# A change to a kernel

A Trainium2 kernel in raw Bass. Each change is traced through the code before it is run; then its result is given, and at the end why.

## The inputs

From the reference program:

~~~python
D_MODEL = 1024
BATCH = 1
SEQ = 512
DEPTH = 2
GRID_W = 64
CTX_LEN = 256
N_MIXERS = 2
D_FF = 4 * D_MODEL
N_MOD = 6
NORM_EPS = 1e-6
MLA_HEADS = 8
MLA_NOPE = 128
MLA_ROPE = 64
MLA_V = 128
MLA_Q_RANK = 384
MLA_KV_RANK = 256
ROPE_BASE = 10000.0
Q_BLOCK = 128
GLA_HEADS = 4
GLA_DK = D_MODEL // 2 // GLA_HEADS
GLA_DV = D_MODEL // GLA_HEADS
GLA_GATE_RANK = 16
GLA_TAU = 16.0
GLA_CHUNK = 64
N_MIXERS_2 = 4
DN_ALPHA = (2.0 * DEPTH) ** 0.25
DN_BETA = (8.0 * DEPTH) ** -0.25
LN_EPS = 1e-5
GDN_HEADS = 8
GDN_DK = D_MODEL // GDN_HEADS
GDN_DV = D_MODEL // GDN_HEADS
GDN_CONV = 4
GDN_CHUNK = 64
RET_HEADS = 4
RET_DK = D_MODEL // RET_HEADS
RET_DV = 2 * D_MODEL // RET_HEADS
RET_CHUNK = 128
RET_ROPE_BASE = 10000.0
GMLP_CHUNK = 128
GMLP_WIDTH = 2 * D_MODEL
GMLP_GROUPS = 8
SB_HEADS = 16
SB_DH = D_MODEL // SB_HEADS
SB_BLOCK = 128
FFN_HIDDEN = ((8 * D_MODEL // 3 + 255) // 256) * 256
FFN_CONV = 3
F32 = jnp.float32
_drawn_inputs = setup_inputs
def setup_inputs(seed=0):
    out = dict(first_inputs(seed))
    for name, value in second_inputs(seed + 1).items():
        if name != "x":
            out[name + "_2"] = value
    return out
def setup_inputs(seed=0):
    import zlib
    import numpy as np
    out = dict(_drawn_inputs(seed))
    spreads = {}
    factors = {'mla_g_q': 8.0,
     'mla_g_kv': 5.35,
     'gla_b_gate': 3.069,
     'gla_g_o': 51.139,
     'cond_b_2': 34.928,
     'ada_b_2': 4.539,
     'ffn_conv_b_2': 8.0,
     'gdn_norm_w_2': 21.352}
    for name, (base, spread) in spreads.items():
        noise = np.random.default_rng([zlib.crc32(name.encode()), seed]).standard_normal(out[name].shape)
        drawn = base * np.exp(spread * noise) if base else spread * noise
        out[name] = jnp.asarray(drawn.astype(out[name].dtype))
    for name, factor in factors.items():
        out[name] = (out[name] * factor).astype(out[name].dtype)
    return out
~~~

## The kernel

This version passes the check below. Parts that the changes do not touch are left out, as marked.

~~~python
import numpy as np
import concourse.bass as bass
from concourse import mybir
from contextlib import ExitStack
ACT = mybir.ActivationFunctionType
ALU = mybir.AluOpType
F32 = mybir.dt.float32
F32R = mybir.dt.float32r
U32 = mybir.dt.uint32
XY = mybir.AxisListType.XY
P = 128
D = 1024
DB = D // P
CTX, SEQ = 256, 512
T = CTX + SEQ
# ... lines 16 to 18 left out
HID = 2816
HIDB = HID // P
MLA_H, NOPE, ROPE, Q_RANK, KV_RANK = 8, 128, 64, 384, 256
# ... lines 22 to 25 left out
QT, KT = T // P, T // P
LT = SEQ // P
LEVELS = [1, 2, 4, 8, 16, 32, 64]
VEC = {}
# ... lines 30 to 61 left out
GROUP0, UNIT0, GROUPS, UNITS, SPLIT0 = {}, {}, {}, {}, {}
# ... lines 63 to 76 left out
MOD_N = 512
MOD_CHUNKS = 6 * D // MOD_N
# ... lines 79 to 89 left out
NORMS = {}
# ... lines 91 to 96 left out
    NORMS[_s] = (_k, _b, _n)
    _b += _n
ADDED = ("y0", "y1", "y0m", "y1m")
class Steps:
    def __init__(self, eng, sem):
        self.eng, self.sem, self.n, self.it, self.per, self.local = eng, sem, 0, None, 0, 0
    def did(self, ins):
        ins.then_inc(self.sem, 1)
        if self.it is None:
            self.n += 1
        else:
            self.local += 1
    def settle(self, but=0):
        v = self.n - but if self.it is None else self.it * self.per + (self.n + self.local - but)
        self.eng.wait_ge(self.sem, v)
    def enter(self, it, per):
        self.it, self.per, self.local = it, per, 0
    def leave(self, iterations):
        assert self.local == self.per, (self.local, self.per)
        self.n, self.it = self.n + iterations * self.per, None
def first_and_second_block(nc, A, out):
    ctx = ExitStack()
    with ctx:
        def sb(name, shape, dt=F32):
            return ctx.enter_context(nc.sbuf_tensor(name, shape, dt))
        def sem(name):
            return ctx.enter_context(nc.semaphore(name))
# ... lines 124 to 129 left out
        xT = sb("xT", [P, DB, T])
        base_tab = sb("base_tab", [P, 2 * P])
        ident, ones = base_tab[:, 0:P], base_tab[:, P:2 * P]
# ... lines 133 to 136 left out
        dcol = sb("dcol", [P, 4, 4, DB, 2])
        ln_col = sb("ln_col", [P, 3, 2, DB])
        eps = sb("eps", [P, 2])
        sq = sb("sq", [P, 2, T])
        rstd = sb("rstd", [P, T])
# ... lines 142 to 172 left out
        sc = ctx.enter_context(nc.psum_tensor("sc", [P, 2, 2, 512], F32))
        at = [0]
# ... lines 175 to 186 left out
        at[0] = 0
        o_tok = carve(LT, D)
        at[0] = 0
        split_parts = carve(3, DB, T)
        y_mlp = carve(DB, T)
        relu = sq
        at[0] = 0
        y_mla = carve(DB, T)
        at[0] = 0
        y_gla = carve(DB, SEQ)
        at[0] = 0
        hid2 = carve(HIDB, SEQ)
        at[0] = 2 * HIDB * SEQ
# ... lines 200 to 202 left out
        at[0] = 0
# ... lines 204 to 220 left out
        at[0] = 0
# ... lines 222 to 231 left out
        at[0] = at_q
        g_kEt = carve(2, 5 * P)
        at[0] = at_S
# ... lines 235 to 240 left out
        at[0] = 3 * DB * T
# ... lines 242 to 249 left out
        at[0] = G_OUT_AT
        g_out = carve(DB, SEQ)
        at[0] = 0
# ... lines 253 to 273 left out
        at[0] = D_OUT_AT
        d_out = carve(GDN_H, SEQ)
        at[0] = 0
# ... lines 277 to 314 left out
        acc_ready = sem("acc_ready")
# ... lines 316 to 321 left out
        ada_done, mod_ready = sem("ada_done"), sem("mod_ready")
        mod_loaded = [sem(f"mod_loaded{s}") for s in range(max(MOD_SLOTS))]
        mod_used = [sem(f"mod_used{s}") for s in range(max(MOD_SLOTS))]
        mod_summed = sem("mod_summed")
# ... lines 326 to 328 left out
        n_sq, n_used = sem("n_sq"), sem("n_used")
        n_std = sem("n_std")
# ... lines 331 to 336 stand in the diff
        p_inv = sem("p_inv")
        relu_free = sem("relu_free")
# ... lines 339 to 357 left out
        def unit(stage, j):
            return acc[:, (UNIT0[stage] + j) % 2]
# ... lines 360 to 373 left out
        def parts(s, k, n):
# ... lines 375 to 394 left out
        def finished(eng, stage, it, j):
            eng.wait_ge(acc_ready, UNIT0[stage] + j + 1 + it * UNITS[stage])
        def emptied(eng, stage, it, j):
            u = UNIT0[stage] + j
            eng.wait_ge(acc_free[u % 2], u // 2 + 1 + it * (UNITS[stage] // 2))
        def claim(eng, stage, it, j):
            u = UNIT0[stage] + j
            if u >= 2:
# ... lines 403 to 408 stand in the diff
            t, r, _ = VEC[name]
            return cols[:, t, r + i:r + i + 1]
        def vec(name, i, n):
            t, r, _ = VEC[name]
            return cols[:, t, r + i:r + i + n]
        def dyncol(name, i):
            t, r, _ = VEC[name]
# ... lines 416 to 418 left out
        def level(l, e, it, heads=12):
# ... lines 420 to 422 left out
        def piece(phase, it, p, by=1):
# ... lines 424 to 428 left out
        def loop_piece(it, p, by=1):
# ... lines 430 to 447 left out
        def _(sp):
# ... lines 449 to 457 left out
            def blocks(w):
# ... lines 459 to 523 left out
            def ffn(i):
# ... lines 525 to 528 left out
                wv, nk = blocks(A["ffn_down_2"][i]), HIDB // 2
# ... lines 530 to 548 left out
        def _(pool):
# ... lines 550 to 552 left out
            for p in range(FIRST_PIECES):
                i, k = divmod(p, DB)
                pool.wait_ge(mod_used[p % FIRST_SLOTS], first_piece(p))
                pool.dma_start(first_w[p % FIRST_SLOTS],
                               w[:, k, 2 * D + i * MOD_N:2 * D + (i + 1) * MOD_N]).then_inc(mod_loaded[p % FIRST_SLOTS], 16)
            with pool.Fori(0, MLA_H // 2) as it:
                for p in range(FIRST_LOOP):
                    s = p % FIRST_SLOTS
                    pool.wait_ge(mod_used[s], loop_piece(it, p))
                    if p < DB:
                        pool.dma_start(first_w[s], w[:, p, bass.ds(it * MOD_N + (2 * D + FIRST_CHUNKS * MOD_N), MOD_N)]).then_inc(mod_loaded[s], 16)
                    else:
                        k = 2 * (p - DB)
# ... lines 566 to 571 stand in the diff
                with pool.Fori(0, MOD_CHUNKS // per) as it:
                    for p in range(MOD_PIECES[phase]):
                        i, k = divmod(p, DB)
                        s = p % MOD_SLOTS[phase]
                        pool.wait_ge(mod_used[s], piece(phase, it, p))
                        pool.dma_start(mod_w[s], w[:, k, bass.ds(it * (per * MOD_N) + i * MOD_N, MOD_N)]).then_inc(mod_loaded[s], 16)
        @block.tensor
        def _(pe):
            def group(stage, it, j, k, n):
# ... lines 581 to 590 left out
            def block_ready(k, after):
                if after is not None:
                    pe.wait_ge(h_ready, after + k + 1)
# ... lines 594 to 603 left out
            def square_sum(name, n, blocks=None):
                _, b0, nb = NORMS[name]
                for b in blocks or range(nb):
                    pe.wait_ge(n_sq, b0 + b + 1)
                    s = sq[:, (b0 + b) % 2]
                    if n == T:
                        for h in range(2):
                            last = pe.matmul(sc[:, 0, h, 0:HALF], ones, s[:, h * HALF:(h + 1) * HALF],
                                             start=b == 0, stop=b == nb - 1)
                    else:
                        last = pe.matmul(sc[:, 0, 0, 0:n], ones, s[:, 0:n], start=b == 0, stop=b == nb - 1)
                    last.then_inc(n_used, 1)
            def added_sum(name, n, begins=False):
                _, b0, nb = NORMS[name]
                for i, (done, count) in enumerate(((n_used, b0 + nb - 1), (n_sq, b0 + nb))):
                    pe.wait_ge(done, count)
                    if n == T:
                        for h in range(2):
                            begun[0], begins = begins, False
                            last = mm(sc[:, 0, h, 0:HALF], ones, sq[:, i, h * HALF:(h + 1) * HALF], i == 0, i == 1)
# ... lines 624 to 634 stand in the diff
            n = vec_rows[0]
            pe.transpose(acc[:, 1, 1, 0:n], vrow[0:n, 0, :], ident[0:n, 0:n]).then_inc(first_turned, 1)
# ... lines 637 to 682 left out
            def mod_sum(phase, it, i, nv):
                p, per = i * DB + DB - 1, MOD_N // P
                pe.wait_ge(mod_used[p % MOD_SLOTS[phase]], piece(phase, it, p) + 1)
                for m in range(per):
                    for v in range(nv):
                        c = MOD_AT + (i * per + m) * nv + v
                        last = pe.matmul(mod_psum[:, bass.ds(it * (MOD_PIECES[phase] // DB * per * nv) + c, 1)],
                                         mod_acc[:, i % 2, v, m * P:(m + 1) * P], ones[:, 0:1], start=True, stop=True)
                last.then_inc(mod_summed, 1)
# ... lines 692 to 716 left out
            with pe.Fori(0, MLA_H // 2) as it:
# ... lines 718 to 752 left out
                def turn(n):
                    nk = 2 if n % QT < 2 else KT
# ... lines 755 to 760 left out
                def weigh(n):
                    e, nk = n // QT, 2 if n % QT < 2 else KT
# ... lines 763 to 793 left out
                        last = mm(o, w[a][:, k, m:m + rows], b, start and i == 0, stop and i == 2)
                return last
# ... lines 796 to 803 stand in the diff
                        for v in range(2):
                            claim(pe, stage, 0, v)
                        for v, k in turns(nk):
# ... lines 807 to 815 left out
                    if j % per == 0:
                        w = split_group(stage, 0, j // per, nk, per * P)
                    claim(pe, stage, 0, j)
                    for k in range(nk):
                        if j == 0:
# ... lines 821 to 828 stand in the diff
            def input_split(k, before):
                pe.wait_ge(x_split, before + k + 1)
# ... lines 831 to 991 left out
            for j in range(2):
                claim(pe, "gdn_gate", 0, j)
                linear(unit("gdn_gate", j), w_ab, 8 * j, seq_h, SEQ, DB, rows=GDN_H,
                       after=32 if j == 0 else None).then_inc(acc_ready, 1)
# ... lines 996 to 1019 left out
            def gdn_pair(it, final):
# ... lines 1021 to 1133 left out
                for e in range(2):
                    last = pe.matmul(unit(S, 27)[:, e, :], ones, sq[:, e, 0:SEQ], start=True, stop=True)
                last.then_inc(acc_ready, 1)
# ... lines 1137 to 1143 stand in the diff
                    for j in range(2):
                        w = split_group(up, it, j, DB, 256)
# ... lines 1146 to 1155 left out
                        for b in range(2):
                            if i == 0 and b == 1:
                                mod_sum(2, it, 0, 1)
                            for k in range(DB):
                                if b == 0 and k == DB // 2:
                                    second_half(up, it, j)
# ... lines 1162 to 1171 stand in the diff
                            if k % nk == nk // 2:
                                second_half(S, it, g)
                            if j == 0 and k % 2 == 0:
                                pe.wait_ge(h2_split, HIDB // 2 * i + k // 2 + 1)
# ... lines 1176 to 1188 stand in the diff
                    w = split_group(S, it, j, DB, 256)
                    claim(pe, S, it, u)
# ... lines 1191 to 1240 left out
                for b in range(4):
                    last = pe.matmul(unit(S, 10)[:, 0, :], ones, r_o[:, b, :], start=b == 0, stop=b == 3)
                last.then_inc(acc_ready, 1)
                claim(pe, S, it, 11)
                for b in range(4):
# ... lines 1246 to 1257 stand in the diff
                    pe.wait_ge(o_moved, t - 1)
                for b in range(DB):
                    last = pe.transpose(flat(sc[:, t % 2])[:, b * P:(b + 1) * P],
                                        xT[:, b, CTX + t * P:CTX + (t + 1) * P], ident)
                last.then_inc(o_turned, 1)
        @block.scalar
        def _(act):
# ... lines 1265 to 1269 left out
            def squares(name, src, n, ready=None):
                _, b0, nb = NORMS[name]
                for b in range(nb):
                    if ready is not None:
                        ready(b)
                    if name in ADDED:
                        act.wait_ge(n_used, b0 + (b if b != 1 else 0))
                    elif b0 + b >= 2:
                        act.wait_ge(n_used, b0 + b - 1)
                    f(squared(name, b)[:, 0:n], src(b), ACT.Square).then_inc(n_sq, 1)
            def deviation(name, n, width, e=0):
                k, b0, nb = NORMS[name]
                act.wait_ge(n_used, b0 + nb)
                i, o = (sc[:, 0, :, 0:HALF], halves(rstd)) if n == T else (sc[:, 0, 0, 0:n], rstd[:, 0:n])
                st.did(f(o, i, ACT.Ln, scale=1.0 / width, bias=eps[:, e:e + 1]))
                st.settle()
                f(o, o, ACT.Exp, scale=-0.5).then_inc(n_std, 1)
# ... lines 1287 to 1292 left out
            def affine(l, q, n, mul0, split=False):
                for b in range(DB):
                    act.wait_ge(n_mul, mul0 + b + 1)
                    if n == T:
                        f(hT[:, b, 0:CTX], hT[:, b, 0:CTX], ACT.Identity, scale=dcol[:, l, q, b, 1:2],
                          bias=mod[:, l, 24 * (q // 2) + b, 1:2])
                    f(hT[:, b, CTX:T], hT[:, b, CTX:T], ACT.Identity, scale=dcol[:, l, q, b, 0:1],
                      bias=mod[:, l, 24 * (q // 2) + b, 0:1]).then_inc(h_ready, 1)
                    if split:
                        high_input(n, b, mul0)
            def modulate(l, q, x0):
                for b in range(DB):
                    act.wait_ge(x_ready, x0 + b + 1)
                    f(hT[:, b, CTX:T], xT[:, b, CTX:T], ACT.Identity, scale=dcol[:, l, q, b, 0:1],
                      bias=mod[:, l, 24 * (q // 2) + b, 0:1]).then_inc(h_ready, 1)
            def modulate_normed(i, mul0, h0, holes):
                for b in range(DB):
                    act.wait_ge(n_mul, mul0 + b + 1)
                    f(hT[:, b, CTX:T], xT[:, b, CTX:T], ACT.Identity, scale=ln_col[:, i, 0, b:b + 1],
                      bias=ln_col[:, i, 1, b:b + 1]).then_inc(h_ready, 1)
                    high_input(SEQ, b, h0, holes)
            def layer_norm_out(l, i, mul0):
                for b in range(DB):
                    act.wait_ge(n_mul, mul0 + b + 1)
                    f(xT[:, b, CTX:T], xT[:, b, CTX:T], ACT.Identity, scale=col("ln_g_2", (2 * l + i) * DB + b),
                      bias=col("ln_b_2", (2 * l + i) * DB + b)).then_inc(x_ready, 1)
            def x_at(b0, seq=False):
                return lambda b: act.wait_ge(x_ready, b0 + b + 1)
            def y_at(stage):
                def at(b):
# ... lines 1323 to 1353 left out
            scale = (NOPE + ROPE) ** -0.5
            S = "mla_pair"
            with act.Fori(0, MLA_H // 2) as it:
                def turned(n):
                    nk = 2 if n % QT < 2 else KT
# ... lines 1359 to 1365 left out
                for n in range(2 * QT):
# ... lines 1367 to 1371 left out
                    f(o, i, ACT.Exp, bias=small[:, n % 2, 1:2], scale=scale,
                      accum_out=small[:, n % 2, 2:3]).then_inc(p_exp, 1)
                    if n:
                        turned(n - 1)
# ... lines 1376 to 1393 stand in the diff
                    hi = x_lo[:, b, :] if stage == "mla_out" else x[0][2]
                    f(hi, src[b], ACT.Copy).then_inc(o_high, 1)
            def mlp(i, n):
                S = f"mlp{i}"
                def quarter(it, final):
                    for u in range(16):
                        if u % 2 == 0 and u < 14:
                            high_weights(S, it, u // 2 + 1)
                        elif u == 14 and not final:
                            high_weights(S, it + 1, 0)
                        if u < 8:
                            finished(act, S, it, u)
                            act.wait_ge(relu_free, it * 8 + (32 * i + u + 1))
                            r = relu[:, u % 2, 0:n]
                            if n == T:
                                free(f(halves(r), unit(S, u)[:, :, 0:HALF], ACT.Relu), S, u)
                            else:
                                free(f(r, unit(S, u)[:, 0, 0:n], ACT.Relu), S, u)
                            emptied(act, S, it, u)
                            f(r, r, ACT.Square).then_inc(hid_square, 1)
                            act.wait_ge(hid_square, it * 8 + (32 * i + u + 1))
                            f(hid_hi[:, u, 0:n], r, ACT.Copy).then_inc(hid_high, 1)
# ... lines 1416 to 1429 left out
            x_seq = lambda b: xT[:, b, CTX:T]
# ... lines 1431 to 1512 left out
            per = 5
# ... lines 1514 to 1555 left out
            with act.Fori(0, GDN_H // 2) as it:
# ... lines 1557 to 1578 left out
                for j, y in ((1, d_U), (2, d_Y)):
                    emptied(act, S, it, j)
                    f(y, y, ACT.Exp, scale=-0.5).then_inc(d_len, 1)
# ... lines 1582 to 1584 left out
                f(d_ET, d_ET, ACT.Exp).then_inc(d_exp, 1)
# ... lines 1586 to 1591 left out
                for l in range(1, 7):
# ... lines 1593 to 1595 left out
                    if l == 2:
                        finished(act, S, it, 9)
                        f(d_v, d_gcR, ACT.Exp).then_inc(d_exp, 1)
# ... lines 1599 to 1605 left out
                f(sq[:, :, 0:SEQ], d_o, ACT.Square).then_inc(d_sq, 1)
                finished(act, S, it, 27)
# ... lines 1608 to 1616 stand in the diff
                    high_weights(up, it, 1)
                    finished(act, up, it, 0)
                    act.wait_ge(f_conv, it * 1 + (HIDB // 2 * i + i + 1))
                    free(f(gpad[:, :, 2:SEQ + 2], unit(up, 0), ACT.Copy), up, 0)
                    act.wait_ge(f_conv, it * 1 + (HIDB // 2 * i + i + 2))
# ... lines 1622 to 1627 left out
                    f(hid2_hi[:, bass.ds(it * 2, 2), :], hid2[:, bass.ds(it * 2, 2), :], ACT.Copy).then_inc(h2_high, 1)
# ... lines 1629 to 1631 left out
                pair(HIDB // 2 - 1, True)
                functions(LN_EXP)
            act.wait_ge(d_done, GDN_H // 2 + 1)
# ... lines 1635 to 1650 stand in the diff
            S = "ret_head"
            def ret_head(it, final):
                for i in range(2):
                    high_weights(S, it, 1 + i)
# ... lines 1655 to 1670 left out
                for b in range(4):
# ... lines 1672 to 1675 left out
                    f(r_sqr[:, b, :], r_o[:, b, :], ACT.Square).then_inc(r_sq, 1)
# ... lines 1677 to 1679 left out
                f(rstd[:, 0:SEQ], rstd[:, 0:SEQ], ACT.Exp, scale=-0.5).then_inc(r_dev, 1)
            with act.Fori(0, RET_H - 1) as it:
                ret_head(it, False)
            ret_head(RET_H - 1, True)
            act.wait_ge(r_done, RET_H + 1)
            out_highs("ret_out", [r_out[:, b, :] for b in range(2 * DB)])
# ... lines 1686 to 1699 stand in the diff
            st = Steps(dve, dve_step)
            tt, ts, stt, cp = dve.tensor_tensor, dve.tensor_scalar, dve.scalar_tensor_tensor, dve.tensor_copy
            MUL, ADD, SUB, MIN, MAX = ALU.mult, ALU.add, ALU.subtract, ALU.min, ALU.max
            def deviation_of(name):
                k, _, _ = NORMS[name]
                dve.wait_ge(n_std, k + 1)
            def add_square(name, b, n):
                _, b0, _ = NORMS[name]
                dve.wait_ge(n_sq, b0 + b + 1)
                if b > 1:
                    dve.wait_ge(n_used, b0 + b)
                tt(sq[:, 0, 0:n], sq[:, 0, 0:n], sq[:, 1, 0:n], ADD).then_inc(n_used, 1 if b > 1 else 2)
            def over_deviation(out, n, x0=None, holes=False):
                for b in range(DB):
                    tt(out[:, b, T - n:T], xT[:, b, T - n:T], rstd[:, 0:n], MUL).then_inc(n_mul, 1)
                    if x0 is not None and b >= 2:
                        low_input(n, b - 2, x0, holes)
                if x0 is not None:
                    low_input(n, DB - 2, x0, holes)
                    low_input(n, DB - 1, x0, holes)
# ... lines 1720 to 1753 left out
            def modulation(l, i0, i1, nv, src=None):
# ... lines 1755 to 1779 left out
            def mod_piece(phase, it, p, vs):
                i, k = divmod(p, DB)
                s = p % MOD_SLOTS[phase]
                if k == 0:
                    dve.wait_ge(mod_summed, MOD_CHUNKS * phase + max(i - (i > 0), 0) + 1 + it * (MOD_PIECES[phase] // DB))
                else:
                    dve.wait_ge(mod_used[(p - 1) % MOD_SLOTS[phase]], piece(phase, it, p - 1) + 1)
                dve.wait_ge(mod_loaded[s], piece(phase, it, p, 16))
                for j, v in enumerate(vs):
                    a = mod_acc[:, i % 2, j, :]
                    if k == 0:
                        ins = ts(a, mod_w[s], cs[:, k, v:v + 1], None, MUL)
                    else:
                        ins = stt(a, mod_w[s], cs[:, k, v:v + 1], a, MUL, ADD)
                ins.then_inc(mod_used[s], 1)
# ... lines 1795 to 1802 left out
            def between(p):
# ... lines 1804 to 1870 left out
            scale = (NOPE + ROPE) ** -0.5
# ... lines 1872 to 1919 left out
            def out_lows(stage, src):
                for b in range(len(src)):
# ... lines 1922 to 1924 left out
                    tt(lo, src[b], hi.bitcast(F32), SUB).then_inc(o_split, 1)
# ... lines 1926 to 1937 left out
            def split_weights(stage, it, j):
                s = (GROUP0[stage] + j) % 2
                n = half_cols(stage, j)
                for h in range(2):
                    c = slice(h * n, (h + 1) * n)
                    dve.wait_ge(w_high, half_group(stage, it, j, h))
                    tt(w_lo[s][:, c], wring[s][:, c], w_hi[s][:, c].bitcast(F32), SUB).then_inc(w_split, 1)
            def low_input(n, b, x0, holes=False):
                dve.wait_ge(x_high, x0 + b + 1)
                if holes:
                    tt(in_two(x_lo[:, b, CTX:T]), in_two(hT[:, b, CTX:T]), x_hole(b).bitcast(F32), SUB).then_inc(x_split, 1)
                    return
                hi = x_hi[:, b, :] if n == T else x_hi_seq[:, b, :]
                tt(x_lo[:, b, T - n:T], hT[:, b, T - n:T], hi.bitcast(F32), SUB).then_inc(x_split, 1)
# ... lines 1952 to 1957 stand in the diff
                            mod_piece(i, it, 2 * u, ((0, 1), (2,))[i])
                        if u % 2 == 0 and u < 14:
                            split_weights(S, it, u // 2 + 1)
                        elif u == 14 and not last:
                            split_weights(S, it + 1, 0)
                        if u < 8:
                            dve.wait_ge(hid_high, it * 8 + (32 * i + u + 1))
                            tt(hid_lo[:, u, 0:n], relu[:, u % 2, 0:n], hid_hi[:, u, 0:n].bitcast(F32),
                               SUB).then_inc(relu_free, 1)
                        else:
                            finished(dve, S, it, u)
                            if n == T:
                                y = halves(y_mlp[:, u - 8, :])
                                ins = tt(y, y, unit(S, u)[:, :, 0:HALF], ADD)
                            else:
                                y = y_mlp[:, u - 8, 0:n]
                                ins = tt(y, y, unit(S, u)[:, 0, 0:n], ADD)
                            free(ins, S, u)
                            for b in {13: (1, 2, 3, 4), 14: (5, 6)}.get(u, ()) if last else ():
                                add_square(f"y{i}m", b, n)
                        if 2 * u < MOD_PIECES[i]:
                            mod_piece(i, it, 2 * u + 1, ((0, 1), (2,))[i])
# ... lines 1980 to 1982 left out
                dve.wait_ge(mod_summed, 1 + MOD_CHUNKS * (i + 1))
                modulation(i + 1, 0, 6, 2 - i)
                dve.wait_ge(mod_ready, 3 + i)
            split_weights("mla_out", 0, 0)
            out_lows("mla_out", [attn[:, b, :] for b in range(MLA_H)])
# ... lines 1988 to 1994 stand in the diff
            for j in range(2):
                split_weights("gla_head", 0, j)
            dve.wait_ge(gate1_high, 1)
            tt(gate1_lo[:, :, :], gate1, gate1_hi[:, :, :].bitcast(F32), SUB).then_inc(gate1_split, 1)
# ... lines 1999 to 2109 left out
            per = 18
# ... lines 2111 to 2118 left out
            split_weights("gla_out", 0, 0)
            out_lows("gla_out", [g_out[:, b, :] for b in range(DB)])
# ... lines 2121 to 2127 stand in the diff
            residual("y1m", SEQ, 1, 3, y_mlp[:, :, 0:SEQ])
            finished(dve, "gdn_gate", 0, 0)
# ... lines 2130 to 2137 left out
            dve.tensor_tensor_scan(d_row[:, 1, :], keep128[0:GDN_H, :], rstd[0:GDN_H, 0:SEQ], 0.0, MUL, ADD).then_inc(d_rows, 1)
# ... lines 2139 to 2146 left out
            tt(d_col[:, 3], gl, d_col[:, 1], SUB).then_inc(d_glr, 1)
# ... lines 2148 to 2157 left out
            with dve.Fori(0, GDN_H // 2) as it:
# ... lines 2159 to 2271 left out
                dve.wait_ge(d_len, it * 3 + 3)
                st.did(stt(d_o, d_o, col("gdn_norm_w", 0), d_Y, MUL, MUL))
# ... lines 2274 to 2340 stand in the diff
                    def pieces(p0):
                        for p in range(p0, p0 + 4 if i == 0 else p0):
                            mod_piece(2, it, p, (2,))
# ... lines 2344 to 2364 left out
                    dve.wait_ge(f_silu, it * 1 + (HIDB // 2 * i + 1))
# ... lines 2366 to 2368 left out
                    dve.wait_ge(h2_high, it * 1 + (HIDB // 2 * i + 1))
                    tt(wide_lo[:, bass.ds(it * 2, 2), :], h, hid2_hi[:, bass.ds(it * 2, 2), :].bitcast(F32), SUB).then_inc(h2_split, 1)
# ... lines 2371 to 2373 left out
                st.leave(HIDB // 2 - 1)
                pair(HIDB // 2 - 1, True)
# ... lines 2376 to 2389 stand in the diff
            tcos, tsin = r_tab[:, 0, :], r_tab[:, 1, :]
            S = "ret_head"
            def ret_head(it, final):
                for i in range(2):
# ... lines 2394 to 2403 left out
                    tt(ob, ob, r_tmp[:, 1, :], ADD).then_inc(r_rotd, 1)
# ... lines 2405 to 2440 left out
            with dve.Fori(0, RET_H - 1) as it:
                st.enter(it, 9)
                ret_head(it, False)
            st.leave(RET_H - 1)
# ... lines 2445 to 2456 stand in the diff
                cp(o_tok[:, t, :], flat(sc[:, t % 2])).then_inc(o_moved, 1)
def tables():
# ... lines 2459 to 2479 left out
    last = np.zeros((P, P), f)
# ... lines 2481 to 2497 left out
def kernel(**inputs):
# ... lines 2499 to 2506 left out
    for name, a in given.items():
        arrays[f"in_{name}"] = a
        A[name] = nc.dram_tensor(f"in_{name}", a.shape, _mybir.dt.from_np(a.dtype), kind="ExternalInput").ap()
# ... lines 2510 to 2513 left out
~~~

## The check

Each version is built for the chip and then run in the instruction-level simulator with its race detector on. The run must end, and the outputs must be finite and agree with the reference within bounds. A version can fail by a data race, a semaphore race, a deadlock, NaN or inf, wrong values, a read of memory that it has not written, or a refusal by the build. The simulator fills memory that was never written with NaN and refuses most reads of bytes that still belong to an earlier tile.

## Change 1, to the kernel above

~~~diff
--- before.py
+++ after.py
@@ -331,6 +331,8 @@
         n_mul, h_ready = sem("n_mul"), sem("h_ready")
         n_mean, n_cent = sem("n_mean"), sem("n_cent")
         x_added = sem("x_added")
+        d_squared, n_var = sem("d_squared"), sem("n_var")
+        y_cleared = sem("y_cleared")
         lat_ready, krope_ready = sem("lat_ready"), sem("krope_ready")
         qrope_ready, s_ready = sem("qrope_ready"), sem("s_ready")
         p_max, p_exp, p_ready = sem("p_max"), sem("p_exp"), sem("p_ready")
@@ -403,6 +405,10 @@
                 eng.wait_ge(acc_free[u % 2], u // 2 + it * (UNITS[stage] // 2))
         def free(ins, stage, j):
             ins.then_inc(acc_free[(UNIT0[stage] + j) % 2], 1)
+        sums = sq.rearrange("p a n -> p (a n)")[:, 0:3 * SEQ].rearrange("p (a n) -> p a n", a=3)
+        x_total, sq_total = sums[:, 0, :], sums[:, 1, :]
+        def ln_square(b):
+            return sums[:, 2, :] if b % 2 == 0 else rstd[:, 0:SEQ]
         def squared(name, b):
             return sq[:, min(b, 1)] if name in ADDED else sq[:, (NORMS[name][1] + b) % 2]
         def col(name, i):
@@ -566,6 +572,9 @@
                         pool.dma_start(first_w[s].rearrange("p (k n) -> p k n", k=2),
                                        cw[:, k:k + 2, bass.ds(it * 256, 256)]).then_inc(mod_loaded[s], 16)
             for phase, ready in enumerate((16, 32, 40)):
+                if phase < 2:
+                    pool.wait_ge(acc_ready, UNIT0[("mla_out", "gla_out")[phase]] + DB)
+                    pool.memset(y_mlp[:, :, 0:(T, SEQ)[phase]], 0.0).then_inc(y_cleared, 1)
                 w = A["ada_w" if phase == 0 else "ada_w_2"][(phase + 1) % 2].rearrange("(k p) n -> p k n", p=P)
                 pool.wait_ge(n_mul, ready)
                 per = MOD_PIECES[phase] // DB
@@ -624,11 +633,20 @@
                     else:
                         last = pe.matmul(sc[:, 0, 0, 0:n], ones, sq[:, i, 0:n], start=i == 0, stop=i == 1)
                 last.then_inc(n_used, 1)
-            def mean_sum(stage, i):
-                pe.wait_ge(x_added, i + 1)
-                pe.matmul(sc[:, 0, 1, :], ones, sq[:, 0, 0:SEQ], start=True, stop=False)
+            def first_mean(i):
+                pe.wait_ge(x_added, 2 * i + 1)
+                pe.matmul(sc[:, 0, 1, :], ones, x_total, start=True, stop=True).then_inc(n_mean, 1)
+            def begin_sums(name, i):
+                pe.wait_ge(n_cent, DB * (i + 1))
+                pe.wait_ge(x_added, 2 * i + 2)
+                pe.matmul(sc[:, 0, 1, :], ones, x_total, start=True, stop=False)
+                pe.wait_ge(n_used, NORMS[name][1] + DB - 1)
+                pe.matmul(sc[:, 0, 0, :], ones, sq_total, start=True, stop=False)
+            def end_sums(name, stage, i):
                 emptied(pe, stage, *divmod(DB - 1, UNITS[stage]))
                 pe.matmul(sc[:, 0, 1, :], ones, xT[:, DB - 1, CTX:T], start=False, stop=True).then_inc(n_mean, 1)
+                pe.wait_ge(n_sq, NORMS[name][1] + DB)
+                pe.matmul(sc[:, 0, 0, :], ones, ln_square(DB - 1), start=False, stop=True).then_inc(n_used, 1)
             seq_h = lambda k: hT[:, k, CTX:T]
             all_h = lambda k: hT[:, k, :]
             pe.wait_ge(first_in, 16 * (1 + len(first_sources)))
@@ -796,8 +814,10 @@
             def turns(nk):
                 together = [(v, k) for k in range(nk - 2) for v in range(2)]
                 return together + [(v, k) for v in range(2) for k in range(nk - 2, nk)]
-            def out_proj(stage, nk, per, squares=None):
+            def out_proj(stage, nk, per, squares=None, norm=None):
                 for j in range(8):
+                    if norm and j == 3:
+                        first_mean(norm[1])
                     if per == 2 and j == 0:
                         w = split_group(stage, 0, 0, nk, per * P)
                         begun[0] = stage != "gla_out"
@@ -821,8 +841,12 @@
                             pe.wait_ge(o_split, OUT0[stage] + k + 1)
                         if j % per == 0 and k == nk // 2:
                             second_half(stage, 0, j // per)
+                        if norm and j == DB - 1 and k == nk - 2:
+                            begin_sums(*norm)
                         last = split_product(unit(stage, j), w, (j % per) * P, k, out_parts(stage, k), k == 0, k == nk - 1)
                     last.then_inc(acc_ready, 1)
+                if norm:
+                    end_sums(norm[0], stage, norm[1])
                 if squares:
                     added_sum(*squares)
             out_proj("mla_out", DB, 2, ("y0", T))
@@ -1137,7 +1161,7 @@
             with pe.Fori(0, GDN_H // 2 - 1) as it:
                 gdn_pair(it, False)
             gdn_pair(GDN_H // 2 - 1, True)
-            out_proj("gdn_out", DB, 2)
+            out_proj("gdn_out", DB, 2, norm=("ln0", 0))
             def ffn(i):
                 up = f"ffn{i}_up"
                 with pe.Fori(0, HIDB // 2) as it:
@@ -1162,10 +1186,17 @@
                                 last = split_product(unit(up, j)[:, b:b + 1], w, b * P, k, hole_parts(k), k == 0, k == DB - 1)
                         last.then_inc(acc_ready, 1)
                 S, nk = f"ffn{i}_down", HIDB // 2
-                with pe.Fori(0, 4) as it:
+                norm = f"ln{i}f"
+                for it in range(4):
                     for j in range(2):
+                        if (it, j) == (1, 1):
+                            first_mean(2 * i + 1)
+                        if i == 0 and (it, j) == (2, 1):
+                            mod_sum(2, MOD_CHUNKS - 1, 0, 1)
                         claim(pe, S, it, j)
                         for k in range(HIDB):
+                            if (it, j, k) == (3, 1, HIDB - 2):
+                                begin_sums(norm, 2 * i + 1)
                             g = 2 * j + k // nk
                             if k % nk == 0:
                                 w = split_group(S, it, g, nk, P)
@@ -1176,13 +1207,8 @@
                             last = split_product(unit(S, j), w, 0, k % nk, [(0, SEQ, hid2_hi[:, k, :], wide_lo[:, k, :])],
                                                  k == 0, k == HIDB - 1)
                         last.then_inc(acc_ready, 1)
-                if i == 0:
-                    mod_sum(2, MOD_CHUNKS - 1, 0, 1)
-            mean_sum("gdn_out", 0)
-            square_sum("ln0", SEQ)
+                end_sums(norm, S, 2 * i + 1)
             ffn(0)
-            mean_sum("ffn0_down", 1)
-            square_sum("ln0f", SEQ)
             S = "ret_head"
             with pe.Fori(0, RET_H) as it:
                 def columns_of(j, u, first=False):
@@ -1246,12 +1272,8 @@
                     pe.wait_ge(r_sq, it * 4 + b + 1)
                     last = pe.matmul(unit(S, 11)[:, 0, :], ones, r_sqr[:, b, :], start=b == 0, stop=b == 3)
                 last.then_inc(acc_ready, 1)
-            out_proj("ret_out", 2 * DB, 1)
-            mean_sum("ret_out", 2)
-            square_sum("ln1", SEQ)
+            out_proj("ret_out", 2 * DB, 1, norm=("ln1", 2))
             ffn(1)
-            mean_sum("ffn1_down", 3)
-            square_sum("ln1f", SEQ)
             pe.wait_ge(x_ready, 64)
             for t in range(LT):
                 if t >= 2:
@@ -1376,18 +1398,12 @@
                     act.wait_ge(p_inv, it * 12 + n + 1)
                     f(prob[:, n % 2, 0:w], prob[:, n % 2, 0:w], ACT.Copy, scale=small[:, n % 2, 3:4]).then_inc(p_ready, 1)
                 turned(2 * QT - 1)
-            def high_weights(stage, it, j):
+            def high_weights(stage, it, j, parts=(0, 1)):
                 s = loaded(act, stage, it, j)
                 n = half_cols(stage, j)
-                for h in range(2):
+                for h in parts:
                     c = slice(h * n, (h + 1) * n)
                     f(w_hi[s][:, c], wring[s][:, c], ACT.Copy).then_inc(w_high, 1)
-            def down_highs(stage):
-                for j in range(1, 4):
-                    high_weights(stage, 0, j)
-                with act.Fori(0, 3) as it:
-                    for j in range(4):
-                        high_weights(stage, it + 1, j)
             def out_highs(stage, src):
                 for b in range(len(src)):
                     x = out_parts(stage, b)
@@ -1608,9 +1624,35 @@
                 free(f(d_Y, unit(S, 27), ACT.Ln, scale=1.0 / P, bias=eps[:, 0:1]), S, 27)
                 emptied(act, S, it, 27)
                 f(d_Y, d_Y, ACT.Exp, scale=-0.5).then_inc(d_len, 1)
-            def layer_norm(name, x0):
-                squares(name, x_seq, SEQ, lambda b: act.wait_ge(n_cent, x0 - 32 + b + 1))
-                deviation(name, SEQ, D, 1)
+            def ln_squares(name, i, stage, blocks):
+                _, b0, _ = NORMS[name]
+                for b in blocks:
+                    if b < 3:
+                        act.wait_ge(n_cent, DB * i + b + 1)
+                    else:
+                        emptied(act, stage, *divmod(b, UNITS[stage]))
+                    if b >= 2:
+                        act.wait_ge(n_used, b0 + b - 1)
+                    f(ln_square(b), xT[:, b, CTX:T], ACT.Square).then_inc(n_sq, 1)
+            def ln_deviation(name, i, between=None):
+                act.wait_ge(n_mean, 2 * i + 2)
+                f(x_total, sc[:, 0, 1, :], ACT.Square, scale=D ** -0.5).then_inc(d_squared, 1)
+                if between:
+                    high_weights(*between, (0,))
+                act.wait_ge(n_var, i + 1)
+                st.did(f(rstd[:, 0:SEQ], sums[:, 2, :], ACT.Ln, scale=1.0 / D, bias=eps[:, 1:2]))
+                st.settle()
+                f(rstd[:, 0:SEQ], rstd[:, 0:SEQ], ACT.Exp, scale=-0.5).then_inc(n_std, 1)
+                if between:
+                    high_weights(*between, (1,))
+            def down_highs(i, follows):
+                stage, name, n = f"ffn{i}_down", f"ln{i}f", 2 * i + 1
+                at = {9: (0, 1), 10: (2, 3), 12: (4,), 14: (5,)}
+                for g in range(1, 16):
+                    ln_squares(name, n, stage, at.get(g, ()))
+                    high_weights(stage, *divmod(g, 4))
+                ln_squares(name, n, stage, (6, 7))
+                ln_deviation(name, n, follows)
             def ffn(i):
                 up = f"ffn{i}_up"
                 def pair(it, final):
@@ -1635,16 +1677,18 @@
             high_weights("gdn_out", 0, 0)
             out_highs("gdn_out", [d_out[:, b, :] for b in range(GDN_H)])
             for j in range(1, 4):
+                if j == 3:
+                    ln_squares("ln0", 0, "gdn_out", (0, 1, 2))
                 high_weights("gdn_out", 0, j)
+            ln_squares("ln0", 0, "gdn_out", (3, 4, 5))
             high_weights("ffn0_up", 0, 0)
-            layer_norm("ln0", 32)
+            ln_squares("ln0", 0, "gdn_out", (6, 7))
+            ln_deviation("ln0", 0)
             act.wait_ge(ln_cols, 1)
             modulate_normed(0, 32, 40, True)
             ffn(0)
             layer_norm_out(0, 0, 32)
-            down_highs("ffn0_down")
-            high_weights("ret_head", 0, 0)
-            layer_norm("ln0f", 40)
+            down_highs(0, ("ret_head", 0, 0))
             const(r_tab[:, :, :], A["tab_ret"].rearrange("p (a n) -> p a n", a=6), rtab_in)
             act.wait_ge(ln_cols, 3)
             modulate_normed(1, 40, 48, False)
@@ -1686,14 +1730,16 @@
             high_weights("ret_out", 0, 1)
             layer_norm_out(0, 1, 40)
             for j in range(2, 8):
+                ln_squares("ln1", 2, "ret_out", {5: (0, 1, 2), 6: (3,), 7: (4,)}.get(j, ()))
                 high_weights("ret_out", 0, j)
+            ln_squares("ln1", 2, "ret_out", (5,))
             high_weights("ffn1_up", 0, 0)
-            layer_norm("ln1", 48)
+            ln_squares("ln1", 2, "ret_out", (6, 7))
+            ln_deviation("ln1", 2)
             modulate_normed(2, 48, 56, True)
             ffn(1)
             layer_norm_out(1, 0, 48)
-            down_highs("ffn1_down")
-            layer_norm("ln1f", 56)
+            down_highs(1, None)
             layer_norm_out(1, 1, 56)
         @block.vector
         def _(dve):
@@ -1952,6 +1998,7 @@
             def mlp(i, n):
                 S = f"mlp{i}"
                 dve.wait_ge(e_ready, 1)
+                dve.wait_ge(y_cleared, i + 1)
                 def quarter(it, last):
                     for u in range(16):
                         if 2 * u < MOD_PIECES[i]:
@@ -1988,7 +2035,6 @@
             split_weights("mla_out", 0, 1)
             out_y("mla_out", T, y_mla, "y0")
             residual("y0", T, 0, 1, y_mla)
-            dve.memset(y_mlp[:, :, :], 0.0)
             split_weights("mlp0", 0, 0)
             normed("h0m", T, 0)
             mlp(0, T)
@@ -2121,7 +2167,6 @@
             split_weights("gla_out", 0, 1)
             out_y("gla_out", SEQ, y_gla, "y1")
             residual("y1", SEQ, 1, 1, y_gla)
-            dve.memset(y_mlp[:, :, 0:SEQ], 0.0)
             split_weights("mlp1", 0, 0)
             normed("h1m", SEQ, DB * 2)
             mlp(1, SEQ)
@@ -2274,67 +2319,87 @@
                 st.settle()
                 tt(d_out[:, bass.ds(it * 2, 2), :], d_o, d_z, MUL).then_inc(d_done, 1)
             st.leave(GDN_H // 2)
-            def add_residual(stage, l, q, loop, x0, phase=None):
-                total = sq[:, 0, 0:SEQ]
+            def add_residual(stage, l, q, x0, name, i, before, after, phase=None):
+                _, b0, _ = NORMS[name]
+                x = lambda b: xT[:, b, CTX:T]
+                def center(b):
+                    stt(x(b), sc[:, 0, 1, :], -1.0 / (2 * P), x(b), MUL, ADD).then_inc(n_cent, 1)
+                def add_squares(b):
+                    dve.wait_ge(n_sq, b0 + b + 1)
+                    if b == 1:
+                        tt(sq_total, ln_square(0), ln_square(1), ADD).then_inc(n_used, 2)
+                    else:
+                        dve.wait_ge(n_used, b0 + b)
+                        tt(sq_total, sq_total, ln_square(b), ADD).then_inc(n_used, 1)
+                def splits(groups):
+                    for group in groups:
+                        split_weights(*group)
                 dve.wait_ge(x_ready, x0)
-                if not loop:
-                    for j in range(8):
-                        if j >= 2:
-                            emptied(dve, stage, 0, j - 1)
+                for j in range(DB):
+                    splits(before.get(j, ()))
+                    at = divmod(j, UNITS[stage])
+                    finished(dve, stage, *at)
+                    free(stt(x(j), unit(stage, at[1])[:, 0, :], dcol[:, l, q, j, 0:1], x(j), MUL, ADD), stage, at[1])
+                    emptied(dve, stage, *at)
+                    if j == 1:
+                        tt(x_total, x(0), x(1), ADD).then_inc(x_added, 1)
+                    elif j == 2:
+                        dve.wait_ge(n_mean, 2 * i + 1)
+                        for b in range(4):
+                            center(b)
+                    elif 3 <= j < 7:
+                        center(j + 1)
+                        if j == 3:
+                            dve.wait_ge(n_cent, DB * i + 3)
+                            ins = tt(x_total, x(2), x(3), ADD)
+                        else:
                             st.settle()
-                            ins = tt(total, xT[:, 0, CTX:T] if j == 2 else total, xT[:, j - 1, CTX:T], ADD)
-                            if j < 7:
-                                st.did(ins)
-                            else:
-                                ins.then_inc(x_added, 1)
-                        finished(dve, stage, 0, j)
-                        free(stt(xT[:, j, CTX:T], unit(stage, j)[:, 0, :], dcol[:, l, q, j, 0:1], xT[:, j, CTX:T], MUL, ADD), stage, j)
-                        if stage == "ret_out" and j < 6:
-                            split_weights(stage, 0, j + 2)
-                        elif stage == "gdn_out" and j in (2, 4):
-                            split_weights(stage, 0, j // 2 + 1)
-                    return
-                st.did(dve.memset(total, 0.0))
+                            ins = tt(x_total, x_total, x(j), ADD)
+                        if j < 6:
+                            st.did(ins)
+                        else:
+                            ins.then_inc(x_added, 1)
+                    for b in {3: (1,), 4: (2,), 5: (3,), 6: (5,)}.get(j, ()):
+                        add_squares(b)
+                    splits(after.get(j, ()))
+                    for b in {5: (4,), 6: (6,)}.get(j, ()):
+                        add_squares(b)
+                    if phase and j == 5:
+                        dve.wait_ge(mod_summed, 1 + MOD_CHUNKS * (phase + 1))
+                        modulation(phase + 1, 0, 6, 1)
+                        dve.wait_ge(mod_ready, 3 + phase)
+            def layer_norm(name, i, x0=None, holes=False, follows=None):
+                _, b0, _ = NORMS[name]
+                def center(b):
+                    st.did(stt(xT[:, b, CTX:T], sc[:, 0, 1, :], -1.0 / D, xT[:, b, CTX:T], MUL, ADD))
+                dve.wait_ge(n_mean, 2 * i + 2)
+                dve.wait_ge(d_squared, i + 1)
+                dve.wait_ge(n_used, b0 + DB)
+                tt(sums[:, 2, :], sc[:, 0, 0, :], x_total, SUB).then_inc(n_var, 1)
+                for b in range(3):
+                    center(b)
+                if follows:
+                    split_weights(*follows)
+                deviation_of(name)
+                for b in range(DB):
+                    if b + 3 < DB:
+                        center(b + 3)
+                    st.settle(min(3, DB - 1 - b))
+                    tt(xT[:, b, CTX:T], xT[:, b, CTX:T], rstd[:, 0:SEQ], MUL).then_inc(n_mul, 1)
+                    if x0 is not None and b >= 2:
+                        low_input(SEQ, b - 2, x0, holes)
+                if x0 is not None:
+                    low_input(SEQ, DB - 2, x0, holes)
+                    low_input(SEQ, DB - 1, x0, holes)
+            def down_residual(i, l, x0):
+                stage = f"ffn{i}_down"
+                if i == 0:
+                    for p in range(DB):
+                        mod_piece(2, MOD_CHUNKS - 1, p, (2,))
                 split_weights(stage, 0, 1)
-                if phase:
-                    for p in range(DB):
-                        mod_piece(phase, MOD_CHUNKS - 1, p, (2,))
-                def quarter(it, last):
-                    for j in range(2):
-                        if j == 0:
-                            split_weights(stage, it, 2)
-                        elif not last:
-                            split_weights(stage, it + 1, 0)
-                        finished(dve, stage, it, j)
-                        x = xT[:, bass.ds(it * 2 + j, 1), CTX:T]
-                        free(stt(x, unit(stage, j)[:, 0:1, :], dcol[:, l, q, bass.ds(it * 2 + j, 1), 0], x, MUL, ADD), stage, j)
-                        if j == 0:
-                            split_weights(stage, it, 3)
-                        elif not last:
-                            split_weights(stage, it + 1, 1)
-                        if j == 0 or not last:
-                            emptied(dve, stage, it, j)
-                            st.settle()
-                            ins = tt(total.unsqueeze(1), total.unsqueeze(1), x, ADD)
-                            if last:
-                                ins.then_inc(x_added, 1)
-                            else:
-                                st.did(ins)
-                with dve.Fori(0, 3) as it:
-                    st.enter(it, 2)
-                    quarter(it, False)
-                st.leave(3)
-                quarter(3, True)
-                if phase:
-                    dve.wait_ge(mod_summed, 1 + MOD_CHUNKS * (phase + 1))
-                    modulation(phase + 1, 0, 6, 1)
-                    dve.wait_ge(mod_ready, 3 + phase)
-            def layer_norm(name, i, x0=None, holes=False):
-                dve.wait_ge(n_mean, i + 1)
-                for b in range(DB):
-                    stt(xT[:, b, CTX:T], sc[:, 0, 1, :], -1.0 / D, xT[:, b, CTX:T], MUL, ADD).then_inc(n_cent, 1)
-                deviation_of(name)
-                over_deviation(xT, SEQ, x0, holes)
+                before = {b: [(stage, *divmod(2 * b + 2, 4))] for b in range(7)}
+                after = {b: [(stage, *divmod(2 * b + 3, 4))] for b in range(7)}
+                add_residual(stage, l, 3, x0, f"ln{i}f", 2 * i + 1, before, after, 2 if i == 0 else None)
             def ffn(i):
                 up = f"ffn{i}_up"
                 def pair(it, last):
@@ -2376,14 +2441,13 @@
             split_weights("gdn_out", 0, 0)
             out_lows("gdn_out", [d_out[:, b, :] for b in range(GDN_H)])
             split_weights("gdn_out", 0, 1)
-            add_residual("gdn_out", 2, 1, False, 32)
-            split_weights("ffn0_up", 0, 0)
+            add_residual("gdn_out", 2, 1, 32, "ln0", 0, {},
+                         {2: [("gdn_out", 0, 2)], 4: [("gdn_out", 0, 3)], 6: [("ffn0_up", 0, 0)]})
             layer_norm("ln0", 0, DB * 3, True)
             dve.memset(gpad[:, :, 0:2], 0.0).then_inc(f_conv, 1)
             ffn(0)
-            add_residual("ffn0_down", 2, 3, True, 40, 2)
-            split_weights("ret_head", 0, 0)
-            layer_norm("ln0f", 1, DB * 4)
+            down_residual(0, 2, 40)
+            layer_norm("ln0f", 1, DB * 4, False, ("ret_head", 0, 0))
             dve.memset(r_tmp[:, :, 0:1], 0.0).then_inc(r_done, 1)
             dve.wait_ge(r_done, 1)
             dve.wait_ge(rtab_in, 16)
@@ -2445,12 +2509,13 @@
             ret_head(RET_H - 1, True)
             out_lows("ret_out", [r_out[:, b, :] for b in range(2 * DB)])
             split_weights("ret_out", 0, 1)
-            add_residual("ret_out", 3, 1, False, 48)
-            split_weights("ffn1_up", 0, 0)
+            after = {j: [("ret_out", 0, j + 2)] for j in range(6)}
+            after[6] = [("ffn1_up", 0, 0)]
+            add_residual("ret_out", 3, 1, 48, "ln1", 2, {}, after)
             layer_norm("ln1", 2, DB * 5, True)
             dve.memset(gpad[:, :, 0:2], 0.0).then_inc(f_conv, 1)
             ffn(1)
-            add_residual("ffn1_down", 3, 3, True, 56)
+            down_residual(1, 3, 56)
             layer_norm("ln1f", 3)
             for t in range(LT):
                 dve.wait_ge(o_turned, t + 1)
~~~

### Trace

1. The diff, in order.
- New semaphores `d_squared`, `n_var`, `y_cleared`.
- `sums` views `sq` as three rows of 512; `ln_square(b)` is row 2 for even b, `rstd` for odd b.
- Pool: `memset` of `y_mlp` after `mla_out` and `gla_out`; two DVE memsets removed; `mlp` waits `y_cleared`.
- PE: `mean_sum`/`square_sum` become `first_mean`, `begin_sums`, `end_sums` on `sc[:, 0, 1]` and `sc[:, 0, 0]`; the ffn down loop is unrolled; `mod_sum(2, 11, ...)` moves to unit 5.
- ACT: `high_weights` gains `parts`; `ln_squares`, `ln_deviation`, `down_highs` interleave squares with weight copies.
- DVE: `add_residual` centres early; `layer_norm` recentres; `down_residual`, `modulation` at j = 5.

2. Is the arithmetic still layer norm? `first_mean` sums x0+x1 over 256 values, and `center` subtracts sum/256 from all eight blocks. Blocks 3 to 7 are shifted before their residual is added, which commutes. Blocks 0 and 1 then sum to zero across partitions, so the second total needs only x2..x6 plus x7 from `end_sums`. `d_squared` yields sum²/1024, `n_var` subtracts it from the square sum, and the Ln scale is 1/1024. The formula is right.

3. Layout: `sums` ends at 3*512 = 1536 = 2*768 elements, exactly `sq`. `sc[:, 0, 0]` and `sc[:, 0, 1]` are 2 KiB each, two banks, so the two open sums do not clear each other's bits.

4. Counts for norm i. `x_added` reaches 2i+1 at j = 1 and 2i+2 at j = 6. `n_mean` reaches 2i+1, then 2i+2. `n_cent` rises by 4 at j = 2 and by 1 at j = 3..6: 8 in all, matching `begin_sums`' `DB * (i + 1)`. `n_used`: +2 for b = 1, +1 for b = 2..6, so b0+7, then `end_sums` gives b0+8. Each wait has one value that meets it.

5. Square slots. b = 2 rewrites row 2 after `n_used >= b0+1`, hence after `add_squares(1)`. b = 3 rewrites `rstd` after b0+2. b = 7 waits b0+6, after block 5 was read. These are covered. `x_total` is rewritten at j = 3 after `n_mean >= 2i+1`, so PE has read it.

6. Deadlock in ffn down? Group order on DVE: 1, then 2,3 around j = 0, 4,5 around j = 1, up to 14,15 around j = 6; ACT copies 1..15. ACT at g = 9 needs `n_cent` 8n+2, produced at DVE j = 2 after unit 2 and `first_mean`; groups 6 and 7 are copied by then. g = 10 needs `add_squares(1)` from j = 3, whose squares came at g = 9. g = 12 needs j = 4, g = 14 needs j = 5. Blocks 6, 7: block 6 needs unit 6 freed; PE's `begin_sums` in unit 7 needs b0+7 from `add_squares(6)`, which needs block 6 only. Block 7 follows unit 7. No cycle.

7. Moved modulation: chunk 11 is summed before unit 5, bringing `mod_summed` to 37 = 1+12*3, and DVE reads it after unit 5. The last piece's first wait is 24+1+11 = 36, met by pair 10. `mod_psum`'s definition is left out; the old `mean_sum` could already write `sc[:, 0, 1]` before that modulation, so nothing printed makes `first_mean` a new danger.

8. Pool memset: `y_mlp` starts at 3*DB*T, `y_mla` and `y_gla` at 0. It begins only when all eight output units are complete, so the projection's inputs have been read. DVE waits `y_cleared` 1 and 2 before adding. Float32 SBUF is legal for Pool. Phase 1's memset sits behind phase 0's pieces, which `mlp0` consumes. Closed.

9. `layer_norm`: DVE waits `d_squared` before reading `sc[:, 0, 1]`, so ACT and DVE do not read that bank together. Centres use `st.did`, and `st.settle(min(3, DB - 1 - b))` waits for exactly centre b, although up to three later centres follow it. That read-after-write on DVE is ordered.

10. Is the corresponding read in `add_residual` ordered? At j = 2, `center(3)` writes x(3) and increments `n_cent` to 8i+4. At j = 3, `free(stt(x(j), unit(stage, at[1])..., x(j), MUL, ADD), ...)` reads x(3) and writes it again. Waits between for `gdn_out`: two `w_high` waits in the group 2 split, then `finished` on unit 3. ACT copies group 2 before its first `ln_squares`, so `w_high` does not carry `n_cent`. PE unit 3 waits `x_added` 1, `acc_free` of unit 1, and group 1 weights: none follows `center(3)`. `dve.wait_ge(n_cent, DB * i + 3)` stands after the `stt` and asks only for 3.

11. Middle trip, j = 4: `center(4)` at j = 3 is followed by the total and `add_squares(1)`, whose waits are `n_cent` 3 and `n_sq` b0+2, both met by older work. Unit 4 of `gdn_out` uses group 2, split before `center(4)`. Again nothing is waited on. j = 5 and 6 are alike. Last trip, j = 7: PE waits `n_cent >= 8(i+1)` in `begin_sums` before unit 7 completes, so `finished` does carry the order there. Only j = 3..6 are open.

12. Does queue order suffice? The Trainium skill's VectorE page says the DRAIN does not make a same-engine read-after-write safe, and needs a semaphore (it also measures one intervening op as removing staleness on silicon). Intervening ops may hide it in values, but supply no semaphore edge for the detector. The kernel itself settles such pairs: `emptied(dve, ...)` before the total, `n_used` before each add, step 9's settle across three intervening ops.

13. Weighing. Numbers, slots and progress close. The open item is x(3)..x(6), rewritten in place by DVE after a centre whose completion nobody awaits, on every schedule of `gdn_out`. The forecast is a data race report there; the remaining doubt is whether the detector accepts same-engine order by itself.

Verdict before the run: it fails with a data race (chance of passing: 32 in 100).

### Result

The version failed with a data race.

~~~text
RaceCondition: Single-core race (core 0)
READ(xT) without proper synchronization with prior op WRITE(xT) which is DVE instruction #1933, but this READ is only synchronized with DVE instructions through #1929.
Prior Instruction I-14065 : DVE TensorScalarPtr out=[dt.float32@xT_set+2560:[[6144, 128], [1, 512]]] in=[dt.float32@sc_set+512:[[2048, 128], [1, 512]], -0.00390625, dt.float32@xT_set+2560:[[6144, 128], [1, 512]]] op0=AluOpType.mult reverse0=False op1=AluOpType.add reverse1=False apply_transpose=False is_tensor_scalar_addr=False is_scalar_tensor_tensor=True is_tensor_tensor_scan=False negate_second_output=False  update:S[n_cent]++1
Current Instruction I-14071 : DVE TensorScalarPtr wait:S[acc_ready]>=462 out=[dt.float32@xT_set+2560:[[6144, 128], [1, 512]]] in=[dt.float32@acc_set+1024:[[2048, 128], [1, 512]], dt.float32@dcol_set+150:[[256, 128], [1, 1]], dt.float32@xT_set+2560:[[6144, 128], [1, 512]]] op0=AluOpType.mult reverse0=False op1=AluOpType.add reverse1=False apply_transpose=False is_tensor_scalar_addr=False is_scalar_tensor_tensor=True is_tensor_tensor_scan=False negate_second_output=False  update:S[acc_free1]++1
~~~

## Trying a fix

Step 10 of the trace found this. The message pairs `center(3)` (factor -0.00390625, `n_cent`, DVE #1933) with unit 3's `stt` on `xT_set+2560`, covered only through #1929. A wait for each block's own centre is needed before its residual; step 11's later trips need the same.

~~~diff
--- before.py
+++ after.py
@@ -2339,4 +2339,6 @@
                     splits(before.get(j, ()))
                     at = divmod(j, UNITS[stage])
+                    if j >= 3:
+                        dve.wait_ge(n_cent, DB * i + j + 1)
                     finished(dve, stage, *at)
                     free(stt(x(j), unit(stage, at[1])[:, 0, :], dcol[:, l, q, j, 0:1], x(j), MUL, ADD), stage, at[1])
~~~

Centre b is increment number b + 1 of norm i, so `DB * i + j + 1` waits for exactly block j's centre, issued one trip earlier on DVE; no cycle arises. It covers all four norms, since they share `add_residual`, and the count of `n_cent` stays 8 per norm. The remaining risk is a second fault that the first one hid, likely around the Pool memset or the moved modulation, whose buffers are partly left out. Chance of passing: 79 in 100.

The patched version passed the check.

The pass confirms that the new wait removes the reported race, and the check found no second fault; the patched version was not run on a chip. It cures the fault and keeps the early centring. The try's "step 11's later trips need the same" is true in `gdn_out` of j = 4 and 5 only: at j = 6 and 7 the `n_used` waits already reach the centre, so the new wait adds no order there.

## Why change 1 failed

The deciding rule is the checker's own: DVE issue order is not synchronization. Before the change every centring stood in `layer_norm`, after all the residual additions, with `n_mean` between them.

The VectorE page of the Trainium skill agrees that DRAIN does not make a same-engine read-after-write safe, but measured one intervening DVE op removing the staleness. Here `split_weights` puts two between the reported pair, so on a chip likely only the checker objects; the page gives no guarantee.

The trace in hindsight. The verdict was right. Step 10 decided it: it named the exact pair and showed that neither the `w_high` waits nor `finished` covers `center(3)`. Step 12's false words are "`n_used` before each add": `add_squares(1)` waits only on `n_sq`, and the `n_used` wait covers b = 2 to 6.

Steps 11 and 13 are also wrong to count j = 6 as open in `gdn_out`. At j = 5, after `center(6)`, `add_squares(4)` waits for `n_used` b0+4, which is the increment of `add_squares(3)`, and DVE issues `add_squares(3)` after `center(6)`. The message counts DVE order "through" an instruction, so that wait reaches `center(6)` before x(6) is read; only j = 3 to 5 are open there.

Step 7's 36 rests on left-out constants, though the printed wait of 37 agrees with it. Step 8 rests partly on left-out carvings near `3 * DB * T`. The failing run settles step 13's doubt: the checker does not accept DVE order alone. The races at j = 4 and 5 were not reported separately; the same new line of the patched version covers them.

To carry over. When an in-place DVE update is moved ahead of another DVE update of the same block, check that an explicit DVE drain stands between them, or that a wait before the later read reaches the earlier write's own increment or that of a later DVE compute instruction; a `finished` wait on PE carries it only if PE waited, directly or through another engine, for one of those increments.
